# A change to a kernel

A Trainium2 kernel in raw Bass. Each change is traced through the code before it is run; then its result is given, and at the end why.

## The inputs

From the reference program:

~~~python
D_MODEL = 2048
BATCH = 1
SEQ = 256
DEPTH = 1
HEAD_DIM = 128
NSA_HEADS = 8
NSA_KV_GROUPS = 2
NSA_HEADS_PER_GROUP = NSA_HEADS // NSA_KV_GROUPS
NSA_WIDTH = NSA_HEADS * HEAD_DIM
NSA_KV = NSA_KV_GROUPS * HEAD_DIM
NSA_BRANCHES = 3
CMP_BLOCK = 32
CMP_STRIDE = 16
CMP_HIDDEN = 512
SEL_BLOCK = 64
N_SELECT = 16
WINDOW = 512
DIFF_HEADS = 4
DIFF_QK_DIM = 128
DIFF_V_DIM = 2 * DIFF_QK_DIM
DIFF_WIDTH = DIFF_HEADS * DIFF_V_DIM
MIX_WIDTH = NSA_WIDTH + DIFF_WIDTH
IN_SIZES = (NSA_WIDTH,
            NSA_KV, NSA_KV,
            NSA_KV, NSA_KV,
            NSA_KV, NSA_KV,
            NSA_HEADS * NSA_BRANCHES,
            NSA_WIDTH,
            2 * DIFF_HEADS * DIFF_QK_DIM,
            2 * DIFF_HEADS * DIFF_QK_DIM,
            DIFF_WIDTH,
            DIFF_WIDTH)
IN_WIDTH = sum(IN_SIZES)
Q_BLOCK = 128
ROPE_THETA = 10000.0
NORM_EPS = 1e-6
SUBLN_EPS = 1e-5
NEG_INF = -1e30
FORCE_SCORE = 1e9
kernel_name = 'hymba_nsa_diffattn_hybrid'
def setup_inputs(seed: int = 0) -> dict:
    key = jax.random.key(seed)
    ks = jax.random.split(key, 16)
    f32 = jnp.float32
    nrm = lambda k, shape, s: jax.random.normal(k, shape, f32) * s
    return {
        'x': nrm(ks[0], (BATCH, SEQ, D_MODEL), 1.0),
        'norm_w': 1.0 + nrm(ks[1], (DEPTH, D_MODEL), 0.01),
        'w_in': nrm(ks[2], (DEPTH, D_MODEL, IN_WIDTH), D_MODEL ** -0.5),
        'cmp_pos': nrm(ks[3], (DEPTH, CMP_BLOCK, HEAD_DIM), 0.1),
        'cmp_k_w1': nrm(ks[4], (DEPTH, CMP_BLOCK * HEAD_DIM, CMP_HIDDEN), (CMP_BLOCK * HEAD_DIM) ** -0.5),
        'cmp_k_w2': nrm(ks[5], (DEPTH, CMP_HIDDEN, HEAD_DIM), CMP_HIDDEN ** -0.5),
        'cmp_v_w1': nrm(ks[6], (DEPTH, CMP_BLOCK * HEAD_DIM, CMP_HIDDEN), (CMP_BLOCK * HEAD_DIM) ** -0.5),
        'cmp_v_w2': nrm(ks[7], (DEPTH, CMP_HIDDEN, HEAD_DIM), CMP_HIDDEN ** -0.5),
        'lam_q1': nrm(ks[8], (DEPTH, DIFF_QK_DIM), 0.1),
        'lam_k1': nrm(ks[9], (DEPTH, DIFF_QK_DIM), 0.1),
        'lam_q2': nrm(ks[10], (DEPTH, DIFF_QK_DIM), 0.1),
        'lam_k2': nrm(ks[11], (DEPTH, DIFF_QK_DIM), 0.1),
        'subln_w': 1.0 + nrm(ks[12], (DEPTH, DIFF_V_DIM), 0.01),
        'w_out': nrm(ks[13], (DEPTH, MIX_WIDTH, D_MODEL), MIX_WIDTH ** -0.5),
        'final_norm_w': 1.0 + nrm(ks[14], (D_MODEL,), 0.01),
    }
def setup_inputs(seed=0):
    import zlib
    import numpy as np
    out = dict(_drawn_inputs(seed))
    spreads = {}
    factors = {'norm_w': 8.0,
     'cmp_pos': 5.129,
     'lam_q1': 2.807,
     'lam_k1': 3.762,
     'lam_q2': 2.878,
     'subln_w': 8.0,
     'final_norm_w': 5.568}
    for name, (base, spread) in spreads.items():
        noise = np.random.default_rng([zlib.crc32(name.encode()), seed]).standard_normal(out[name].shape)
        drawn = base * np.exp(spread * noise) if base else spread * noise
        out[name] = __import__('jax').numpy.asarray(drawn.astype(out[name].dtype))
    for name, factor in factors.items():
        out[name] = (out[name] * factor).astype(out[name].dtype)
    return out
~~~

## The kernel

This version passes the check below. Parts that the changes do not touch are left out, as marked.

~~~python
from contextlib import ExitStack
import numpy as np
import concourse.bass as bass
from concourse import mybir
P = 128
D_MODEL, SEQ, HEAD = 2048, 256, 128
TT = SEQ // P
KT = D_MODEL // P
CH = 4
NB = 512
CMP_BLOCK, CMP_STRIDE, CMP_HIDDEN = 32, 16, 512
N_CMP = (SEQ - CMP_BLOCK) // CMP_STRIDE + 1
NC = 16
SCALE = float(HEAD) ** -0.5
NEG = -1e30
NORM_EPS, SUBLN_EPS = 1e-6, 1e-5
LAMBDA_INIT = 0.8 - 0.6
THETA = 10000.0
COLS = {}
_at = 0
for _n, _w in (("qa", 1024), ("kc", 256), ("vc", 256), ("ks", 256), ("vs", 256), ("kw", 256), ("vw", 256),
               ("gate", 24), ("za", 1024), ("qb", 1024), ("kb", 1024), ("vb", 1024), ("zb", 1024)):
    COLS[_n] = (_at, _w)
    _at += _w
N_GATE = 24
BLOCKS = [("kc", "vc"), ("ks", "kw"), ("vs", "vw"), ("qa", 0), ("qa", 1), ("qb", 0), ("kb", 0), ("qb", 1),
          ("kb", 1), ("vb", 0), ("vb", 1), ("za", 0), ("za", 1), ("zb", 0), ("zb", 1)]
N_IN = len(BLOCKS)
N_OUT = D_MODEL // NB
# ... lines 30 to 37 stand in the diff
LAST = {s[:2]: c for c, s in enumerate(STREAM)}
HALVED = [c for c, s in enumerate(STREAM) if s[0] not in ("ck", "cv")]
PLACE = {c: i for i, c in enumerate(HALVED)}
# ... lines 41 to 68 stand in the diff
C_N = 492
def unit_a(u):
    return u // 2, 1 + u % 2
def program(nc, stream, w_gate, xT, x, norm_w, cmp_pos, ck_w2, cv_w2, lam, subln_w, final_w, consts, out):
    f32, f32r, bf16 = mybir.dt.float32, mybir.dt.float32r, mybir.dt.bfloat16
    ALU, ACT, AX = mybir.AluOpType, mybir.ActivationFunctionType, mybir.AxisListType
    with ExitStack() as ctx:
        base = (nc.sbuf_base + 31) // 32 * 32
        top = [base]
        def region(n):
            top[0] += n
            return top[0] - n
        def sb(name, shape, dt=f32, at=None):
            n = int(np.prod(shape[1:])) * (2 if dt == bf16 else 4)
            return nc.alloc_sbuf_tensor_at(name, shape, dt, offset=region((n + 31) // 32 * 32) if at is None else at)
# ... lines 84 to 90 stand in the diff
        wlo = sb("wlo", [P, SPLIT, CH * NB], f32r)
        r1, r2, r3 = region(32768), region(16384), region(8192)
        r_e, r_p = region(6144), region(6144)
        r_s = region(8192)
        stage = sb("stage", [P, TT, NB], at=r_s)
        stage2 = sb("stage2", [P, TT, NB], at=r_s + 4096)
        sq = sb("sq", [P, D_MODEL], at=r_s)
        const = sb("const", [P, C_N])
        const16 = sb("const16", [P, 2 * P], bf16)
        small = sb("small", [P, 64])
        gate = sb("gate", [P, TT, N_GATE])
        kcmpT = sb("kcmpT", [P, 2 * NC])
        nw = sb("nw", [P, KT])
# ... lines 104 to 110 stand in the diff
        qbT = sb("qbT", [P, 8, SEQ], at=r1)
        kbT = sb("kbT", [P, 8, SEQ], at=r1 + 8192)
        vb = sb("vb_hi", [P, TT, 1024], f32r, at=r1 + 16384)
        ob = sb("ob", [P, TT, 1024], at=r1 + 24576)
        vbd = sb("vbd", [P, 2, P], at=r1 + 24576)
        pcT = sb("pcT", [P, TT, P], at=r1 + 24576 + 4096)
        cs = sb("cs", [P, TT, 8, NC], at=r1 + 24576 + 5120)
        ce = sb("ce", [P, TT, 8, NC], at=r1 + 24576 + 6144)
        fw = sb("fw", [P, D_MODEL], at=r1 + 16384)
        xTs = sb("xTs", [P, KT, SEQ], at=r2)
        warm = sb("warm", [P, P], bf16, at=r2 - 256)
        qaT = sb("qaT", [P, 8, SEQ], at=r2)
        kaT = sb("kaT", [P, 4, SEQ], at=r2 + 8192)
        va = sb("va_hi", [P, TT, NB], f32r, at=r2 + 12288)
        vb_lo = sb("vb_lo", [P, TT, 1024], f32r, at=r2)
        subw = sb("subw", [P, 2 * HEAD], at=r2 + 15360)
# ... lines 127 to 132 stand in the diff
        e0 = sb("e0", [P, 4, P], at=r_e)
        e1 = sb("e1", [P, 4, SEQ], at=r_e + 2048)
        gwf = sb("gwf", [P, KT, N_GATE], at=r_e)
        gw = sb("gw", [P, KT, 32], at=r_e + 4 * KT * N_GATE)
        pT = sb("pT_hi", [P, 3, NB], f32r, at=r_p)
        junk = sb("junk", [P, 2, NB], at=r_p)
        kvcT = sb("kvcT", [P, 4, SEQ], at=r_p)
        zT = [sb("zT0", [P, 4, SEQ], at=r1), sb("zT1", [P, 4, SEQ], at=r1 + 4096)] + [sb("zT2", [P, 4, SEQ], at=r_e)] * 2
        assert top[0] <= nc.sbuf_usable_end, (top[0], nc.sbuf_usable_end)
        cos = const[:, C_COS:C_COS + 128].rearrange("p (t d) -> p t d", t=TT)
        sin = const[:, C_SIN:C_SIN + 128].rearrange("p (t d) -> p t d", t=TT)
        ident = const[:, C_ID:C_ID + 128]
        cadd = const[:, C_CADD:C_CADD + 32].rearrange("p (t n) -> p t n", t=TT)
        c01 = const[:, C_C01:C_C01 + 32].rearrange("p (t n) -> p t n", t=TT)
        sel4 = const[:, C_SEL:C_SEL + 32]
        parity = const[:, C_HM:C_HM + 2]
        half = const[:, C_HALF:C_HALF + 4]
        ident16, mask16 = const16[:, 0:P], const16[:, P:2 * P]
        rstd, nrstd, ssq = small[:, 0:2], small[:, 2:4], small[:, 4:6]
        nmax, sums, coef = small[:, 6:14], small[:, 14:22], small[:, 22:30]
        nlam, lamd = small[:, 30:31], small[:, 32:34]
        ssb, rsb = small[:, 34:38], small[:, 38:42]
        ssy, rsy = small[:, 42:50], small[:, 50:52]
        ssyt, ssyl = small[:, 52:54], small[:, 54:58]
        posT = sb("posT", [P, CMP_BLOCK])
        cstat = sb("cstat", [P, 2, TT * 8])
        assert top[0] <= nc.sbuf_usable_end, (top[0], nc.sbuf_usable_end)
        def bank(name, n=1):
            return ctx.enter_context(nc.psum_tensor(name, [P, n, NB] if n > 1 else [P, NB], f32))
        acc = [bank(f"acc{i}") for i in range(3)]
        S = bank("S", 3)
# ... lines 164 to 170 left out
        raw_in = [sem(f"raw_in{i}") for i in range(RAW)]
        row_in = [sem(f"row_in{i}") for i in range(ROW_RAW)]
# ... lines 173 to 176 left out
        nw_in, warm_ready, x_in, const_in, subw_in, fw_in, w2_in, gw_in, lam_in = (
            sem(n) for n in ("nw_in", "warm_ready", "x_in", "const_in", "subw_in", "fw_in", "w2_in", "gw_in", "lam_in"))
        h_hi, h_lo = sem("h_hi"), sem("h_lo")
        first_hi, first_lo = sem("first_hi"), sem("first_lo")
        x_squared, rstd_steps, tables = sem("x_squared"), sem("rstd_steps"), sem("tables")
# ... lines 182 to 184 left out
        kvc_turned, kvc_taken = sem("kvc_turned"), sem("kvc_taken")
        heads_turned, z_turned = sem("heads_turned"), sem("z_turned")
        mask_ready = sem("mask_ready")
        blk_zero, blk_sum = sem("blk_zero"), sem("blk_sum")
        hid_done, hid_taken, hid_turned, hid_act = (sem(n) for n in ("hid_done", "hid_taken", "hid_turned", "hid_act"))
        cmp_out, kcmp_ready, vbd_ready = sem("cmp_out"), sem("kcmp_ready"), sem("vbd_ready")
        gw_ready, g_done, g_taken, g_turned, g_exp = (
            sem(n) for n in ("gw_ready", "g_done", "g_taken", "g_turned", "g_exp"))
        lam_sums, lam_exp = sem("lam_sums"), sem("lam_exp")
        scores_done, max_ready, exp_done, probs_ready = (
            sem(n) for n in ("scores_done", "max_ready", "exp_done", "probs_ready"))
        probs_turned, pT_hi_ready, pT_lo_ready, pv_done, o_taken = (
            sem(n) for n in ("probs_turned", "pT_hi_ready", "pT_lo_ready", "pv_done", "o_taken"))
        cs_done, cs_masked, cs_shift, ce_done, pc_ready, pc_turned, pcT_ready, pc_taken = (
            sem(n) for n in ("cs_done", "cs_masked", "cs_shift", "ce_done", "pc_ready", "pc_turned", "pcT_ready", "pc_taken"))
        ob_squared, ob_rstd, ob_ready = (sem(n) for n in ("ob_squared", "ob_rstd", "ob_ready"))
        zb_ready, mix_f, mix_hi, mix_lo = (sem(n) for n in ("zb_ready", "mix_f", "mix_hi", "mix_lo"))
        y_squared, yw_ready, y_sum, y_rstd, y_out_s, y_out_v = (
            sem(n) for n in ("y_squared", "yw_ready", "y_sum", "y_rstd", "y_out_s", "y_out_v"))
        y_half, y_last, yw_last, half_done = (sem(n) for n in ("y_half", "y_last", "yw_last", "half_done"))
        stored, vstep, pstep = sem("stored"), sem("vstep"), sem("pstep")
        READERS = {b: "v" for b in range(N_IN + N_OUT)}
        READERS.update({0: "vs", 2: "sv", 9: "sv", 10: "sv", 11: "s", 12: "s", 13: "s", 14: "s"})
        def reads(engine, uses):
            return sum(engine in READERS[n // TT] for n in range(uses))
# ... lines 210 to 215 stand in the diff
        def turned(b):
            return SQ // 2 * ROPE.index(b)
        def ends(c):
            return c in LAST.values()
        def wait_used(eng, c):
            if c in (K_END, V_END):
                eng.wait_ge(hid_done, 1 + (STREAM[c][0] == "cv"))
            elif ends(c):
                eng.wait_ge(acc_done, TT * (block_of(c) + 1))
            else:
                eng.wait_ge(chunk_used, sum(not ends(i) for i in range(c + 1)))
        def firsts(c, k):
            return sum(c2 < c or (c2 == c and k2 <= k) for c2, k2, n in W_PIECES if k2 + n < CH)
        def x_piece(eng, p):
            k, n = X_PIECES[p]
            eng.dma_start(xTs[:, k:k + n, :], xT[:, k:k + n, :]).then_inc(xT_in[p], 16)
        block = ctx.enter_context(nc.Block())
        @block.sync
        def _(sp):
            for i, (c, k, n) in enumerate(W_PIECES):
                if (c, k) in ((0, 0), (2, 0)):
                    x_piece(sp, 0 if c == 0 else 3)
                sp.dma_start(raw[:, c, k * NB:(k + n) * NB], stream[c, :, k * NB:(k + n) * NB]).then_inc(w_in[i], 16)
            x_piece(sp, 4)
            x_piece(sp, 5)
            for c in LOADS:
                if c in ROW_PLACE:
# ... lines 243 to 249 stand in the diff
                sp.wait_ge(lo_ready, n - RAW + 1)
                if c == RELOAD:
                    sp.wait_ge(pv_done, TT * N_UNITS)
                    sp.dma_start(x_nat[:, :, :], x.rearrange("(t p) d -> p t d", p=P)).then_inc(x_in, 16)
                sp.dma_start(raw[:, n % RAW, :], stream[c, :, :]).then_inc(raw_in[n % RAW], 16)
                if RAW < c <= RAW + TT:
                    t = c - RAW - 1
                    sp.dma_start(x_nat[:, t, :], x[t * P:(t + 1) * P, :]).then_inc(x_in, 16)
            for n in (1, 0, 2, 3):
                if n:
                    sp.wait_ge(y_out_v, n)
                else:
                    sp.wait_ge(y_out_s, 1)
                sp.dma_start(out[0:P, n * NB:(n + 1) * NB], x_nat[:, 0, n * NB:(n + 1) * NB]).then_inc(stored, 16)
            sp.wait_ge(y_out_v, N_OUT)
            sp.wait_ge(y_out_s, TT)
            sp.dma_start(out[P:2 * P, 0:2 * NB], x_nat[:, 1, 0:2 * NB]).then_inc(stored, 16)
            sp.wait_ge(stored, 16 * (N_OUT + 2))
        @block.gpsimd
        def _(pool):
            def link(ins):
                link.n += 1
                ins.then_inc(pstep, 1)
                pool.wait_ge(pstep, link.n)
            link.n = 0
# ... lines 275 to 284 left out
            pool.wait_ge(x_squared, TT)
# ... lines 286 to 303 left out
            for b in ROPE:
# ... lines 305 to 326 left out
        def _(act):
# ... lines 328 to 332 left out
            def split_hi(c):
                n = PLACE[c]
                act.wait_ge(raw_in[n % RAW], 16 * (n // RAW))
                wait_used(act, HALVED[n - SPLIT])
                act.activation(whi[:, n % SPLIT, :], raw[:, n % RAW, :], ACT.Copy).then_inc(hi_ready, 1)
            def split_hi_piece(i):
                c, k, n = W_PIECES[i]
                act.wait_ge(w_in[i], 16)
                if c >= SPLIT and k == 0:
                    wait_used(act, c - SPLIT)
                act.activation(whi[:, c % SPLIT, k * NB:(k + n) * NB], raw[:, c, k * NB:(k + n) * NB], ACT.Copy)\
                    .then_inc(hi_ready if k + n == CH else first_hi, 1)
            def h_hi_piece(k):
                act.activation(hT[0][:, k, :], xTs[:, k, :], ACT.Copy, scale=nw[:, k:k + 1]).then_inc(h_hi, 1)
            def x_hi(c, i):
                if c in H_AT:
                    k = CH * H_AT[c] + i
                    for p, (k0, _) in enumerate(X_PIECES):
# ... lines 351 to 353 left out
            def start(c):
                for i in range(CH):
                    x_hi(c, i)
                    for p, (c2, k2, _) in enumerate(W_PIECES):
# ... lines 358 to 376 left out
            def take_hid(k):
                act.wait_ge(hid_done, k + 1)
# ... lines 379 to 457 left out
            act.dma_start(posT[:, :], cmp_pos).then_inc(const_in, 16)
            start(1)
            def take(c, t):
                for b in (2, 9, 10):
                    if c == LAST["in", b]:
                        take_v(b, t)
                for b in range(11, N_IN):
                    if c == LAST["in", b]:
                        silu_z(b, t)
            for c in range(N_CHUNKS):
                take(c - 1, 1)
                for u in range(N_UNITS):
                    if c == UNIT_AT[u] + 4:
                        take_pT(u)
                if c + 2 < 4:
                    start(c + 2)
                elif c in PLACE and PLACE[c] + 2 < len(HALVED):
                    for i in range(CH):
                        x_hi(c + 2, i)
                    split_hi(HALVED[PLACE[c] + 2])
                if c == 4:
                    act.dma_start(gwf[:, :, :], w_gate).then_inc(gw_in, 16)
                if c == HEADS_AT[0] + 1:
                    take_kvc()
# ... lines 482 to 488 stand in the diff
                        if t:
                            act.wait_ge(x_squared, t)
                        act.activation(sq[:, :], x_nat[:, t, :], ACT.Square, accum_out=ssq[:, t:t + 1])\
                            .then_inc(x_squared, 1)
                if c == 6:
                    act.wait_ge(rstd_steps, 2)
                    take_vc()
                if c == GATE_AT + 1:
                    act.wait_ge(g_done, 1)
                    act.activation(gT[:, :], O[:, 1, 0:SEQ], ACT.Copy).then_inc(g_taken, 1)
                if c == GATE_TURN + 1:
                    act.wait_ge(g_turned, 1)
# ... lines 501 to 506 stand in the diff
                    take_hid(0)
                if c == HID_TURN[0] + 1:
                    silu_hid(0)
                if c == KEYS_AT + 1:
                    act.wait_ge(cmp_out, 1)
# ... lines 512 to 523 stand in the diff
                for u in range(N_UNITS):
                    if c == UNIT_AT[u] + 1:
                        exps(u)
                if c == UNIT_AT[1] + 5:
                    take_oa(0)
                if c == UNIT_AT[3] + 5:
                    take_oa(1)
                for u in range(N_A, N_UNITS):
                    if c == UNIT_AT[u] + 5:
                        square_ob(u)
                if c == UNIT_AT[5]:
                    act.wait_ge(pv_done, TT * N_A)
                    act.dma_start(subw[:, :], subln_w.partition_broadcast(P)).then_inc(subw_in, 16)
                if c == UNIT_AT[-1] + 6:
                    act.wait_ge(pv_done, TT * N_UNITS)
                    act.dma_start(fw[:, :], final_w.partition_broadcast(P)).then_inc(fw_in, 16)
                for b in range(11, N_IN):
                    if c == MIX_AT[b]:
                        mix_hi_part(b)
                for n in range(N_OUT - 1):
                    if c == LAST["out", n] + 2:
                        for t in range(TT):
                            square_y(n, t)
                take(c, 0)
            for t in range(TT):
# ... lines 549 to 555 left out
        def _(dve):
# ... lines 557 to 562 left out
            def split_lo(c):
                n = PLACE[c]
                dve.wait_ge(hi_ready, n + 1)
                dve.tensor_tensor(wlo[:, n % SPLIT, :], raw[:, n % RAW, :], whi[:, n % SPLIT, :].bitcast(f32), ALU.subtract)\
                    .then_inc(lo_ready, 1)
            def x_lo(c, i):
                if c in H_AT:
                    k = CH * H_AT[c] + i
# ... lines 571 to 573 left out
            def start(c):
                for i in range(CH):
                    x_lo(c, i)
                    for c2, k2, n in W_PIECES:
                        if (c2, k2) == (c, i):
                            last = k2 + n == CH
# ... lines 580 to 584 left out
                            dve.tensor_tensor(wlo[:, c % SPLIT, at], raw[:, c, at], whi[:, c % SPLIT, at].bitcast(f32),
# ... lines 586 to 589 left out
            def rope(b, t):
                n = ROPE.index(b)
# ... lines 592 to 595 left out
                if n > 1:
                    dve.wait_ge(heads_turned, turned(ROPE[n - 1]))
# ... lines 598 to 617 left out
            def turn_heads(b, rows):
                n = ROPE.index(b)
                if rows[0] == 0:
# ... lines 621 to 623 left out
                    if b == 5:
                        dve.wait_ge(hid_done, 2)
# ... lines 626 to 648 left out
            def take_v_lo(b, t):
# ... lines 650 to 652 left out
                if b == 2:
                    dve.wait_ge(x_squared, TT)
# ... lines 655 to 729 left out
            def take(c, t):
                for b in ROPE[1:]:
                    if c == LAST["in", b]:
                        rope(b, t)
                for b in (2, 9, 10):
                    if c == LAST["in", b]:
                        take_v_lo(b, t)
                for n in range(N_OUT - 1):
                    if c == LAST["out", n]:
# ... lines 739 to 741 left out
            for c in range(N_CHUNKS):
                take(c - 1, 1)
                if c == LAST["in", Z[-1]] + 1:
                    gate_ob(Z[-1])
                    turn_z(Z[-1], range(0, 2))
                if c == VALUES_AT + 1:
# ... lines 748 to 760 left out
                    dve.wait_ge(tables, 2 * TT)
                    for t in range(TT):
                        rope(0, t)
                if c + 2 < 4:
                    start(c + 2)
                elif c in PLACE and PLACE[c] + 2 < len(HALVED):
                    for i in range(CH):
                        x_lo(c + 2, i)
                    split_lo(HALVED[PLACE[c] + 2])
                if c + 2 == RELOAD:
                    dve.wait_ge(x_in, 16 * TT + 16)
                if c == LAST["in", Z[-1]] + 2:
                    turn_z(Z[-1], range(2, 4))
                for k, w in enumerate(("ck", "cv")):
                    if c == (8, 13)[k]:
                        dve.wait_ge(kvc_taken, TT)
                        dve.wait_ge(blk_zero, 2)
                        src = bass.AP(kvcT, kvcT[:, 2 * k:2 * k + 2, :].offset,
                                      [list(kvcT[:, :, :].ap[0]), [1, CMP_BLOCK], [SEQ, 2], [CMP_STRIDE, N_CMP]])
                        dve.tensor_tensor(blkf[w][:, :, :, 0:N_CMP], src,
                                          posT[:, :].unsqueeze(2).unsqueeze(3).to_broadcast([P, CMP_BLOCK, 2, N_CMP]),
                                          ALU.add).then_inc(blk_sum, 1)
                if c == 7:
                    dve.wait_ge(gw_in, 16)
                    dve.wait_ge(blk_zero, 3)
# ... lines 786 to 792 stand in the diff
                    dve.tensor_reduce(lamd, lamp[:, :, :], AX.X, ALU.add).then_inc(lam_sums, 1)
                if c == GATE_TURN + 2:
# ... lines 795 to 800 stand in the diff
                    cst = cs[:, :, :, :].rearrange("p t h n -> p (t h) n")
                    dve.wait_ge(cs_done, TT)
                    for t in range(TT):
                        dve.tensor_tensor(cs[:, t, :, :], S[:, 0, t * P:(t + 1) * P].rearrange("p (h n) -> p h n", h=8),
                                          cadd[:, t:t + 1, :].to_broadcast([P, 8, NC]), ALU.add).then_inc(cs_masked, 1)
                    dve.wait_ge(cs_masked, TT)
# ... lines 807 to 813 stand in the diff
                    link(dve.reciprocal(cstat[:, 1, :], cstat[:, 0, :]))
                    c3 = cstat[:, 1, :].rearrange("p (t h) -> p t h", t=TT)
                    g0 = gate[:, :, :].rearrange("p t (h b) -> p t h b", b=3)[:, :, :, 0]
                    link(dve.tensor_tensor(c3, c3, g0, ALU.mult))
                    for t in range(TT):
                        last = dve.tensor_tensor(ce[:, t, :, :], ce[:, t, :, :], c01[:, t:t + 1, :].to_broadcast([P, 8, NC]),
                                                 ALU.mult)
                    link(last)
                    dve.tensor_tensor(cet, cet, cstat[:, 1, :].unsqueeze(2).to_broadcast([P, TT * 8, NC]), ALU.mult)\
                        .then_inc(pc_ready, 1)
                for u in range(N_UNITS):
                    if c == UNIT_AT[u] + 1:
                        maxes(u)
                    if c == UNIT_AT[u] + 2:
                        (weights if u < N_A else weights_b)(u)
                for u in range(N_A, N_UNITS):
                    if c == UNIT_AT[u] + 5:
                        take_ob(u)
                for b in ROPE[1:]:
                    if c == HEADS_AT[b]:
                        turn_heads(b, range(0, 2))
                    if c == HEADS_AT[b] + 1:
                        turn_heads(b, range(2, 4))
                for b in Z:
                    if c == Z_AT[b] and b < Z[-1]:
# ... lines 839 to 880 left out
        def _(pe):
            shared = {"units": 0, "pT": 0}
            def products(c, tiles=(0, 1)):
                kind, _, j = STREAM[c]
# ... lines 885 to 887 left out
                s = PLACE[c] % SPLIT
                if c in H_AT:
                    pe.wait_ge(h_hi, CH * (j + 1))
                    pe.wait_ge(h_lo, CH * (j + 1))
# ... lines 892 to 896 left out
                for t in tiles:
# ... lines 898 to 901 left out
                    for i in range(CH):
                        k = CH * j + i
# ... lines 904 to 915 left out
            def last_products(c, t):
                n, s = TT * block_of(c) + t, PLACE[c] % SPLIT
                banks_free()
                for h, (to, first, done) in enumerate(((acc_bank(n)[:, 0:NB // 2], False, half_done),
                                                       (S[:, 0, 0:NB // 2], True, acc_done))):
                    at = slice(h * NB // 2, (h + 1) * NB // 2)
                    for i in range(CH):
                        k = CH * STREAM[c][2] + i
                        xh, xl = (m[:, k % 8, t * P:(t + 1) * P] for m in mixT[k // 8])
                        wh, wl = (w[:, s, i * NB:(i + 1) * NB][:, at] for w in (whi, wlo))
                        pe.matmul(to, xh, wh, start=first and i == 0, stop=False)
                        pe.matmul(to, xh, wl, start=False, stop=False)
                        last = pe.matmul(to, xl, wh, start=False, stop=k == KT - 1)
                    last.then_inc(done, 1)
            def first_products(c):
                _, b, j = STREAM[c]
                for i in range(CH):
                    k = CH * j + i
                    piece = [(c2, k2, n) for c2, k2, n in W_PIECES if (c2, k2) == (c, i)]
                    wh, wl = (w[:, c % SPLIT, i * NB:(i + 1) * NB] for w in (whi, wlo))
                    xh, xl = ([h[:, k, t * P:(t + 1) * P] for t in range(TT)] for h in hT)
                    pe.wait_ge(h_hi, k + 1)
                    for _, k2, n in piece:
                        pe.wait_ge(hi_ready if k2 + n == CH else first_hi, c + 1 if k2 + n == CH else firsts(c, k2))
                    for t in range(TT):
                        pe.matmul(acc_bank(TT * b + t), xh[t], wh, start=k == 0, stop=False)
                    pe.wait_ge(h_lo, k + 1)
                    for t in range(TT):
                        pe.matmul(acc_bank(TT * b + t), xl[t], wh, start=False, stop=False)
                    for _, k2, n in piece:
                        pe.wait_ge(lo_ready if k2 + n == CH else first_lo, c + 1 if k2 + n == CH else firsts(c, k2))
                    for t in range(TT):
                        last = pe.matmul(acc_bank(TT * b + t), xh[t], wl, start=False, stop=False)
                last.then_inc(chunk_used, 1)
            def products_cmp(c):
# ... lines 951 to 963 stand in the diff
                if shared["units"]:
                    pe.wait_ge(exp_done, 8 * shared["units"])
                if shared["pT"]:
                    pe.wait_ge(pT_lo_ready, 3 * shared["pT"])
            def turn_kvc():
                pe.wait_ge(const_in, 32)
                for t in range(TT):
                    pe.wait_ge(rope_ready, t + 1)
                    pe.wait_ge(acc_read["s"], t + 1)
                    for h in range(4):
                        last = pe.transpose(S[:, 1 + t, h * P:(h + 1) * P], stage[:, t, h * P:(h + 1) * P], ident)
                    last.then_inc(kvc_turned, 1)
            def gate_products():
                pe.wait_ge(gw_ready, 1)
                for k in range(KT):
                    i = k % 4
                    last = pe.matmul(O[32 * i:32 * (i + 1), 1, 0:SEQ], gw[:, k, :], xTs[:, k, :], start=k < 4,
                                     stop=k >= KT - 4, tile_position=(0, 32 * i))
                last.then_inc(g_done, 1)
            def turn_gates():
                pe.wait_ge(g_taken, 1)
                pe.wait_ge(kvc_taken, TT)
                banks_free()
                for t in range(TT):
# ... lines 988 to 1016 left out
            def cmp_scores(t):
                if t == 0:
                    banks_free()
                    pe.wait_ge(kcmp_ready, 1)
                    pe.wait_ge(heads_turned, turned(4))
                for h in range(8):
                    for i in range(4):
                        last = pe.matmul(S[32 * i:32 * (i + 1), 0, (8 * t + h) * NC:(8 * t + h + 1) * NC],
                                         qaT[:, h, t * P + 32 * i:t * P + 32 * (i + 1)],
                                         kcmpT[:, (h // 4) * NC:(h // 4 + 1) * NC], start=True, stop=True,
                                         tile_position=(0, 32 * i))
                last.then_inc(cs_done, 1)
            def turn_cmp():
                banks_free()
                pe.wait_ge(pc_ready, 1)
                for t in range(TT):
                    last = pe.transpose(S[:, 0, t * P:(t + 1) * P], ce[:, t, :, :].rearrange("p h n -> p (h n)"), ident)
                last.then_inc(pc_turned, 1)
            def scores(u):
                if u < N_A:
                    g, br = unit_a(u)
                    maps = [(qaT[:, 4 * g + i, :], kaT[:, 2 * (br - 1) + g, :]) for i in range(4)]
                else:
                    maps = [(qbT[:, 4 * m + 2 * (u - N_A) + h, :], kbT[:, 4 * m + 2 * (u - N_A) + h, :])
                            for m in range(2) for h in range(2)]
# ... lines 1042 to 1047 stand in the diff
                    for i, (q, k) in enumerate(maps):
                        dst = S[:, 0, i * P:(i + 1) * P] if t == 0 else S[:, 1 + i // 2, (i % 2) * SEQ:(i % 2 + 1) * SEQ]
                        last = pe.matmul(dst, q[:, t * P:(t + 1) * P], k[:, 0:w], start=True, stop=True)
                    last.then_inc(scores_done, 1)
                shared["units"] = u + 1
# ... lines 1053 to 1060 stand in the diff
                for k, (t, kt) in enumerate(((0, 0), (1, 0), (1, 1))):
                    n = 4 if a else 2
                    pe.wait_ge(probs_ready, before + n * (t + 1))
                    e = e0 if t == 0 else e1
                    for i in range(n):
                        last = pe.transpose(S[:, k, i * P:(i + 1) * P], e[:, i, kt * P:(kt + 1) * P], ident)
                    last.then_inc(probs_turned, 1)
                shared["pT"] = u + 1
            def pv_a(u):
                g, br = unit_a(u)
                first, lastu = u % 2 == 0, u % 2 == 1
                if u == 0:
                    pe.wait_ge(vbd_ready, 1)
                    pe.wait_ge(acc_read["v"], reads("v", TT * 3))
                if u == 2:
                    pe.wait_ge(o_taken, TT)
                for t in range(TT):
                    for kt in range(t + 1):
                        pe.wait_ge(pT_lo_ready, 3 * u + t + kt + 1)
                        vh, vl = (v[:, kt, (2 * (br - 1) + g) * P:(2 * (br - 1) + g + 1) * P] for v in (va, va_lo))
                        pe.matmul(O[:, t, :], vh, pT[:, t + kt, :], start=first and kt == 0, stop=False)
                        pe.matmul(O[:, t, :], vh, pT_lo[:, t + kt, :], start=False, stop=False)
                        last = pe.matmul(O[:, t, :], vl, pT[:, t + kt, :], start=False, stop=False)
                    if first:
                        last.then_inc(pv_done, 1)
                if lastu:
                    pe.wait_ge(pcT_ready, 1)
                    for n, (t, i) in enumerate(((0, 0), (1, 2), (0, 1), (1, 3), (0, 2), (1, 0), (0, 3), (1, 1))):
# ... lines 1089 to 1112 left out
                            pe.matmul(dst, ph, vh, start=kt == 0, stop=False)
                            pe.matmul(dst, ph, vl, start=False, stop=False)
                            last = pe.matmul(dst, pl, vh, start=False, stop=kt == t)
                    last.then_inc(pv_done, 1)
            pe.wait_ge(warm_ready, 1)
            for i in range(WARM_UP):
                pe.matmul(acc_bank(0)[:, 0:P], warm[:, :], warm[:, :], start=True, stop=True)
            for c in range(N_CHUNKS - SPLIT):
                if STREAM[c][0] in ("ck", "cv"):
                    products_cmp(c)
                else:
                    products(c)
                if c == HEADS_AT[0]:
                    turn_kvc()
                if c == GATE_AT:
                    gate_products()
                if c == GATE_TURN:
                    turn_gates()
                for k in range(2):
                    if c == HID_TURN[k]:
                        turn_hid(k)
                if c == CMP_SCORES_AT:
                    for t in range(TT):
                        cmp_scores(t)
                if c == KEYS_AT:
# ... lines 1138 to 1144 stand in the diff
                        turn_probs(u)
                    if c == UNIT_AT[u] + 4:
                        (pv_a if u < N_A else pv_b)(u)
                for u in range(N_UNITS):
                    if c == UNIT_AT[u]:
                        scores(u)
            for t in range(TT):
                for c in range(N_CHUNKS - SPLIT, N_CHUNKS - t):
                    products(c, (t,))
            last_products(N_CHUNKS - 1, 1)
def _tables():
    f = np.float32
    pos = np.arange(SEQ, dtype=f)
    inv = f(THETA) ** (-np.arange(0, HEAD, 2, dtype=f) / f(HEAD))
    ang = (pos[:, None] * inv[None, :]).astype(f)
    c = np.zeros((P, C_N), f)
    rows = lambda a: a.reshape(TT, P, -1).transpose(1, 0, 2).reshape(P, -1)
    c[:, C_COS:C_COS + 128] = rows(np.cos(ang))
    c[:, C_SIN:C_SIN + 128] = rows(np.sin(ang))
    c[:, C_ID:C_ID + P] = np.eye(P, dtype=f)
    n = np.arange(NC)
    seen = (n * CMP_STRIDE + CMP_BLOCK - 1 <= np.arange(SEQ)[:, None]) & (n < N_CMP)
    c[:, C_CADD:C_CADD + 32] = rows(np.where(seen, 0.0, NEG).astype(f))
    c[:, C_C01:C_C01 + 32] = rows(seen.astype(f))
    c[:, C_SEL:C_SEL + 32] = np.tile(np.eye(32, dtype=f), (4, 1))
# ... lines 1170 to 1172 left out
def kernel(x, norm_w, w_in, cmp_pos, cmp_k_w1, cmp_k_w2, cmp_v_w1, cmp_v_w2, lam_q1, lam_k1, lam_q2, lam_k2,
# ... lines 1174 to 1178 left out
    def cols(name, part=None):
        at, w = COLS[name]
        return w_in[:, at:at + w] if part is None else w_in[:, at + part * NB:at + (part + 1) * NB]
    def chunks(w):
        return w.reshape(-1, CH, P, NB).transpose(0, 2, 1, 3).reshape(-1, P, CH * NB)
    parts = {("in", b): chunks(np.concatenate([cols(s[0]), cols(s[1])], axis=1) if isinstance(s[1], str) else cols(*s))
             for b, s in enumerate(BLOCKS)}
    parts["ck", 0], parts["cv", 0] = chunks(a(cmp_k_w1)[0]), chunks(a(cmp_v_w1)[0])
    parts.update({("out", n): chunks(w_out[:, n * NB:(n + 1) * NB]) for n in range(N_OUT)})
    tiles = lambda w: a(w.reshape(-1, P, w.shape[-1]).transpose(1, 0, 2))
    arrays = {
        "stream": a(np.stack([parts[k, b][j] for k, b, j in STREAM])),
# ... lines 1191 to 1197 left out
        "lam": a(np.stack([a(v)[0] for v in (lam_q1, lam_k1, lam_q2, lam_k2)])),
# ... lines 1199 to 1208 left out
~~~

## The check

Each version is built for the chip and then run in the instruction-level simulator with its race detector on. The run must end, and the outputs must be finite and agree with the reference within bounds. A version can fail by a data race, a semaphore race, a deadlock, NaN or inf, wrong values, a read of memory that it has not written, or a refusal by the build. The simulator fills memory that was never written with NaN and refuses most reads of bytes that still belong to an earlier tile.

## Change 1, to the kernel above

~~~diff
--- before.py
+++ after.py
@@ -30,8 +30,9 @@
 _in = [("in", b, j) for b in range(N_IN) for j in range(KT // CH)]
 _cmp = [(w, 0, j) for w in ("ck", "cv") for j in range(CMP_BLOCK // CH)]
 STREAM = [("in", b, j) for b, j in ((0, 0), (1, 0), (0, 1), (1, 1), (0, 2), (0, 3), (1, 2), (1, 3))] + _in[8:9]
-for _i in range(0, 16, 2):
-    STREAM += _in[9 + max(_i - 1, 0):10 + _i] + _cmp[_i:_i + 2]
+for _i in range(0, 16, 4):
+    STREAM += _in[9 + max(_i - 3, 0):10 + _i] + _cmp[_i:_i + 4]
+STREAM += _in[22:24]
 STREAM += _in[24:]
 STREAM += [("out", n, j) for n in range(N_OUT) for j in range(KT // CH)]
 N_CHUNKS = len(STREAM)
@@ -41,28 +42,29 @@
 ROWS = [c for c, s in enumerate(STREAM) if s[0] in ("ck", "cv")]
 ROW_PLACE = {c: i for i, c in enumerate(ROWS)}
 ROPE = [0, 1, 3, 4, 5, 6, 7, 8]
-HEADS_AT = {b: {0: 7, 5: LAST["in", b] + 3}.get(b, LAST["in", b] + 2) for b in ROPE}
+HEADS_AT = {b: {0: 7}.get(b, LAST["in", b] + 2) for b in ROPE}
 Z = [11, 12, 13, 14]
 Z_AT = {b: LAST["in", b] + 1 for b in Z}
 MIX_AT = {b: LAST["in", b] + (2 if b == 14 else 3) for b in Z}
 Q_BLOCKS = (3, 4, 5, 7)
 SQ = 32
-GATE_AT, GATE_TURN = 9, 13
-CMP_SCORES_AT = 42
+GATE_AT, GATE_TURN = 9, 17
+CMP_SCORES_AT, CMP_PROBS_AT = 39, 42
 UNIT_AT = [40, 44, 48, 52, 56, 60]
 N_UNITS = len(UNIT_AT)
 N_A = 4
 K_END, V_END = LAST["ck", 0], LAST["cv", 0]
-HID_TURN, KEYS_AT, VALUES_AT = (K_END + 2, CMP_SCORES_AT), K_END + 6, CMP_SCORES_AT + 1
+HID_TURN, KEYS_AT, VALUES_AT = (K_END + 4, CMP_SCORES_AT), K_END + 12, CMP_SCORES_AT + 2
+LAM_AT = V_END + 2
 H_AT = {0: 0, 2: 1, 4: 2, 5: 3}
 W_PIECES = [(0, i, 1) for i in range(4)] + [(c, i, 2) for c in (1, 2, 3) for i in (0, 2)]
 X_PIECES = [(0, 1), (1, 1), (2, 2), (4, 4), (8, 4), (12, 4)]
 WARM_UP = 40
 RELOAD = 72
-RAW, SPLIT, ROW_RAW = 4, 3, 2
-LOADS = HALVED[RAW:9] + ROWS[:ROW_RAW]
+RAW, SPLIT, ROW_RAW = 4, 3, 4
+LOADS = HALVED[RAW:9] + ROWS[:2] + HALVED[9:12] + ROWS[2:4]
 for _i in range(0, len(ROWS), ROW_RAW):
-    _n = sum(c < ROWS[_i] for c in HALVED) + RAW + 1
+    _n = sum(c < ROWS[_i] for c in HALVED) + RAW + 2
     LOADS += [c for c in HALVED[:_n] if c >= RAW and c not in LOADS] + ROWS[_i + ROW_RAW:_i + 2 * ROW_RAW]
 LOADS += [c for c in HALVED[RAW:] if c not in LOADS]
 C_COS, C_SIN, C_ID, C_CADD, C_C01, C_SEL, C_HM, C_HALF = 0, 128, 256, 384, 416, 448, 480, 488
@@ -84,7 +86,7 @@
         r_x = region(4 * TT * D_MODEL)
         x_nat = sb("x_nat", [P, TT, D_MODEL], at=r_x)
         pT_lo = sb("pT_lo", [P, 3, NB], f32r, at=r_x)
-        va_lo = sb("va_lo", [P, TT, NB], f32r, at=r_x + 4 * 3 * NB)
+        va_lo = sb("va_lo", [P, TT, NB], f32r, at=r_x + 12288)
         hT = [sb("hT_hi", [P, KT, SEQ], f32r), sb("hT_lo", [P, KT, SEQ], f32r)]
         raw = sb("raw", [P, RAW, CH * NB])
         whi = sb("whi", [P, SPLIT, CH * NB], f32r)
@@ -104,7 +106,8 @@
         r1b = r1 + 16896
         blkf = {"ck": sb("kblkf", [P, CMP_BLOCK, 2, NC], at=r1b), "cv": sb("vblkf", [P, CMP_BLOCK, 2, NC], at=r1 + 24576)}
         hid = sb("hid", [P, CMP_HIDDEN], at=r1 + 28672)
-        row_raw = sb("row_raw", [P, ROW_RAW, CH * NB], at=r1)
+        row_raw = sb("row_raw", [P, 2, CH * NB], at=r1)
+        row_x = sb("row_x", [P, 6 * NB], at=r_x)
         hidT = sb("hidT", [P, 4, 2 * NC], at=r1b + 2048)
         hidT8 = sb("hidT8", [P, 4, 8, NC], at=r1b + 2560)
         gT = sb("gT", [P, SEQ], at=r1b + 4608)
@@ -127,6 +130,7 @@
         mixT = [[sb("mixA_hi", [P, 8, SEQ], f32r, at=r2), sb("mixA_lo", [P, 8, SEQ], f32r, at=r2 + 8192)],
                 [sb("mixB_hi", [P, 8, SEQ], f32r, at=r1), sb("mixB_lo", [P, 8, SEQ], f32r, at=r1 + 8192)]]
         w2 = {"ck": sb("w2k", [P, 4, HEAD], at=r3), "cv": sb("w2v", [P, 4, HEAD], at=r3 + 2048)}
+        row_3 = sb("row_3", [P, 2 * NB], at=r3 + 4096)
         lamv = sb("lamv", [P, 4, HEAD], at=r3 + 4096)
         lamp = sb("lamp", [P, 2, HEAD], at=r3 + 6144)
         oaT = sb("oaT", [P, TT, 8, P], at=r3)
@@ -210,6 +214,15 @@
         def values(b, t):
             at = slice(0, NB) if b == 2 else slice((b - 9) * NB, (b - 8) * NB)
             return [m[:, t, at] for m in ((va, va_lo) if b == 2 else (vb, vb_lo))]
+        def row_parts(c):
+            n = ROW_PLACE[c] % ROW_RAW
+            if n < 2:
+                return [row_raw[:, n, :]]
+            return [row_x[:, 0:4 * NB]] if n == 2 else [row_x[:, 4 * NB:], row_3[:, :]]
+        def row_of(c, i):
+            parts = row_parts(c)
+            n = CH // len(parts)
+            return parts[i // n][:, i % n * NB:(i % n + 1) * NB]
         def block_of(c):
             kind, b, _ = STREAM[c]
             return b if kind == "in" else N_IN + b
@@ -243,7 +256,12 @@
                     m = ROW_PLACE[c]
                     if m >= ROW_RAW:
                         wait_used(sp, ROWS[m - ROW_RAW])
-                    sp.dma_start(row_raw[:, m % ROW_RAW, :], stream[c, :, :]).then_inc(row_in[m % ROW_RAW], 16)
+                    if m == 2:
+                        sp.wait_ge(x_squared, TT)
+                    parts = row_parts(c)
+                    w = CH * NB // len(parts)
+                    for i, part in enumerate(parts):
+                        sp.dma_start(part, stream[c, :, i * w:(i + 1) * w]).then_inc(row_in[m % ROW_RAW], 16)
                     continue
                 n = PLACE[c]
                 sp.wait_ge(hi_ready, n - RAW + 1)
@@ -482,7 +500,6 @@
                 if c == 7:
                     act.dma_start(w2["ck"][:, :, :], ck_w2).then_inc(w2_in, 16)
                     act.dma_start(w2["cv"][:, :, :], cv_w2).then_inc(w2_in, 16)
-                    act.dma_start(lamv[:, :, :], lam.partition_broadcast(P)).then_inc(lam_in, 16)
                 if c == 5:
                     act.wait_ge(x_in, 16 * TT)
                     for t in range(TT):
@@ -501,6 +518,7 @@
                     for t in range(TT):
                         act.activation(gate[:, t, :], S[:, 1, 32 * t:32 * t + N_GATE], ACT.Exp, scale=nrstd[:, t:t + 1])\
                             .then_inc(g_exp, 1)
+                if c == LAM_AT + 8:
                     act.wait_ge(lam_sums, 1)
                     act.activation(lamd, lamd, ACT.Exp).then_inc(lam_exp, 1)
                 if c == K_END + 1:
@@ -512,12 +530,15 @@
                     act.activation(kcmpT[:, :], O[:, 0, P:P + 2 * NC], ACT.Copy).then_inc(kcmp_ready, 1)
                 if c == V_END + 1:
                     take_hid(1)
+                if c == LAM_AT:
+                    act.wait_ge(hid_done, 2)
+                    act.dma_start(lamv[:, :, :], lam.partition_broadcast(P)).then_inc(lam_in, 16)
                 if c == HID_TURN[1] + 1:
                     silu_hid(1)
                 if c == CMP_SCORES_AT + 2:
                     act.wait_ge(cs_shift, 1)
                     act.activation(ce[:, :, :, :], cs[:, :, :, :], ACT.Exp).then_inc(ce_done, 1)
-                if c == CMP_SCORES_AT + 5:
+                if c == CMP_PROBS_AT + 5:
                     act.wait_ge(pc_turned, 1)
                     act.activation(pcT[:, :, :], S[:, 0, 0:SEQ].rearrange("p (t q) -> p t q", t=TT), ACT.Copy)\
                         .then_inc(pcT_ready, 1)
@@ -786,7 +807,7 @@
                     dve.wait_ge(nw_in, 16)
                     dve.tensor_tensor(gw[:, :, 0:N_GATE], gwf[:, :, :], nw[:, :].unsqueeze(2).to_broadcast([P, KT, N_GATE]),
                                       ALU.mult).then_inc(gw_ready, 1)
-                if c == 11:
+                if c == LAM_AT + 7:
                     dve.wait_ge(lam_in, 16)
                     lv = lamv[:, :, :].rearrange("p (m s) d -> p m s d", m=2)
                     link(dve.tensor_tensor(lamp[:, :, :], lv[:, :, 0, :], lv[:, :, 1, :], ALU.mult))
@@ -795,6 +816,7 @@
                     dve.wait_ge(g_exp, TT)
                     link(dve.tensor_scalar(gate[:, :, :], gate[:, :, :], 1.0, None, ALU.add))
                     link(dve.reciprocal(gate[:, :, :], gate[:, :, :]))
+                if c == LAM_AT + 11:
                     dve.wait_ge(lam_exp, 1)
                     link(dve.scalar_tensor_tensor(nlam, lamd[:, 1:2], -LAMBDA_INIT, lamd[:, 0:1], ALU.add, ALU.subtract))
                 if c == CMP_SCORES_AT + 1:
@@ -807,7 +829,7 @@
                     link(dve.tensor_reduce(cstat[:, 0, :], cst[:, :, 0:N_CMP], AX.X, ALU.max))
                     dve.tensor_tensor(cst, cst, cstat[:, 0, :].unsqueeze(2).to_broadcast([P, TT * 8, NC]), ALU.subtract)\
                         .then_inc(cs_shift, 1)
-                if c == CMP_SCORES_AT + 3:
+                if c == CMP_PROBS_AT:
                     cet = ce[:, :, :, :].rearrange("p t h n -> p (t h) n")
                     dve.wait_ge(ce_done, 1)
                     link(dve.tensor_reduce(cstat[:, 0, :], cet[:, :, 0:N_CMP], AX.X, ALU.add))
@@ -951,13 +973,13 @@
                 kind, _, j = STREAM[c]
                 k = 0 if kind == "ck" else 1
                 m = ROW_PLACE[c]
-                pe.wait_ge(row_in[m % ROW_RAW], 16 * (m // ROW_RAW + 1))
+                pe.wait_ge(row_in[m % ROW_RAW], 16 * len(row_parts(c)) * (m // ROW_RAW + 1))
                 if j == 0:
                     pe.wait_ge(blk_sum, k + 1)
                 for i in range(CH):
                     last = pe.matmul(O[32 * i:32 * (i + 1), k, :],
                                      blkf[kind][:, CH * j + i, :, :].rearrange("p g n -> p (g n)"),
-                                     row_raw[:, m % ROW_RAW, i * NB:(i + 1) * NB], start=j == 0, stop=j == CMP_BLOCK // CH - 1,
+                                     row_of(c, i), start=j == 0, stop=j == CMP_BLOCK // CH - 1,
                                      tile_position=(0, 32 * i))
                 last.then_inc(hid_done if ends(c) else chunk_used, 1)
             def banks_free():
@@ -1042,6 +1064,7 @@
                 banks_free()
                 if u == 0:
                     pe.wait_ge(g_exp, TT)
+                    pe.wait_ge(cs_masked, TT)
                 pe.wait_ge(heads_turned, turned({0: 3, 1: 3, 2: 4, 3: 4}.get(u, 8)))
                 for t in range(TT):
                     w = (t + 1) * P
@@ -1053,8 +1076,6 @@
             def turn_probs(u):
                 a = u < N_A
                 banks_free()
-                if u == 0:
-                    pe.wait_ge(cs_masked, TT)
                 if u == 1:
                     pe.wait_ge(pcT_ready, 1)
                 before = sum(8 if v < N_A else 4 for v in range(u))
@@ -1138,7 +1159,7 @@
                     cmp_keys()
                 if c == VALUES_AT:
                     cmp_values()
-                if c == CMP_SCORES_AT + 4:
+                if c == CMP_PROBS_AT + 4:
                     turn_cmp()
                 for u in range(N_UNITS):
                     if c == UNIT_AT[u] + 3:
~~~

### Trace

1. The hunks in order.
- STREAM: compression rows come in fours instead of pairs, with `_in[22:24]` appended.
- Constants: HEADS_AT for block 5, GATE_TURN 17, CMP_SCORES_AT 39, new CMP_PROBS_AT 42, HID_TURN, KEYS_AT, VALUES_AT, LAM_AT, ROW_RAW 4, LOADS.
- SBUF: `va_lo` moves to r_x+12288; `row_raw` is fixed at 2 slots; new `row_x` (r_x, 12288 B) and `row_3` (r3+4096, 4096 B).
- New `row_parts` and `row_of`; SP row loads wait on x_squared at m == 2 and may be two DMAs.
- ACT: lamv load and lam exp move; the pcT copy is tied to CMP_PROBS_AT. DVE: lam product, nlam and compressed probabilities move.
- PE: row wait and operand; the cs_masked wait moves from turn_probs(0) to scores(0); turn_cmp is tied to CMP_PROBS_AT.

2. STREAM by hand. Positions 0-8 are unchanged. i=0: in9 at 9, ck0-3 at 10-13. i=4: in10-13 at 14-17, ck4-7 at 18-21. i=8: in14-17 at 22-25, cv0-3 at 26-29. i=12: in18-21 at 30-33, cv4-7 at 34-37. Then in22-23 at 38-39 and in24 at 40. No chunk is lost or doubled, and everything from 40 on keeps its place. LAST: b2 15, b3 23, b4 31, b5 39. K_END 21, V_END 37, so HID_TURN (25, 39), KEYS_AT 33, VALUES_AT 41, LAM_AT 39. HEADS_AT: b3 25, b4 33, b5 41, b6 45.

3. Can SP starve PE under the new LOADS? HALVED is 0-9, 14-17, 22-25, 30-33, 38 on. First come chunks 4-8, rows 0-1, then indices 9-11, then rows 2-3. Index 11 waits lo_ready 8, the split of index 7, done in DVE iteration 5; its ACT half needs only chunk 4 used. Row 2 waits `x_squared` = 2, incremented in ACT iteration 5 after x_in 32, and those x loads are issued with chunks 5 and 6, earlier on SP. No row is needed before PE chunk 10, so there is no cycle.

Middle trip, _i=4: _n = 14+6 = 20, indices 16-19, then rows 8-11. Index 19 waits lo_ready 16, the split of index 15 in iteration 17, needing chunk 16 used. Rows 4-7, needed at 18-21, were issued already. Row 11 waits row 7, which is K_END, hence hid_done 1. _i=8: _n = 24; index 23 needs iteration 25, before rows 12-15 serve 34-37. Last, _i=12: _n = 28, no more rows. The order never asks for something later than itself.

4. Row counts. Slot 3 gets two DMAs of 16 each per use; PE waits `16 * len(row_parts(c)) * (m // ROW_RAW + 1)`: m=3 gives 32, m=7 64, m=15 128. Could a later use's increments satisfy an earlier wait? Row m+4 is issued only after `wait_used(sp, ROWS[m - ROW_RAW])`, and the full count is asked for. Closed. `row_of(c, i)` for slot 3: n=2, parts 0,0,1,1, offsets 0,512; the DMA halves are i*1024. They agree. Operands stay f32 SBUF, 512 wide.

5. Is row_x safe over x_nat? x_nat is 16384 B; row_x takes 0-12288, va_lo 12288-16384, so they are disjoint. x_nat's printed early reader is the Square, which increments x_squared; SP waits for 2 before the first row_x write, and row 3 follows on the same queue. va_lo's writer also waits `dve.wait_ge(x_squared, TT)`. pT_lo (0-6144) overlaps row_x, but unit 0's pT comes from transposes at chunk 43, behind the last row matmul at 37; the Trainium skill (TensorE) says matmuls complete in program order. RELOAD waits pv_done.

6. Is row_3 safe? r3 holds w2 at 0-4096, lamv at 4096-6144, lamp at 6144-7168. The lamv load left c == 7; it is now at 39 behind `act.wait_ge(hid_done, 2)`, past every row_3 read. lamp is written at DVE 46 after lam_in. oaT covers all of r3: take_oa(0) is ACT 49, and ACT at 47 waited lam_sums, incremented by the reduction that reads lamp. w2's last user is cmp_values at 41. Clean.

7. The lambda chain: DVE 46 sums, ACT 47 exp, DVE 50 nlam, first consumer weights_b at 58. ACT 47 also holds the pcT copy that PE turn_probs(1) at 47 awaits. DVE 46 needs lam_in and ACT 45 work only; no loop forms.

8. Gates: turn_gates at PE 17, exp at ACT 18, DVE at 19. S bank 1 was used by turn_kvc, guarded by `pe.wait_ge(kvc_taken, TT)`. gate is read at DVE 42. O bank 1 with the gate sums is taken at ACT 10, and `g_taken` is awaited at PE 17, before cv rows write bank 1 at 26.

9. Compressed scores at 39. PE runs turn_hid(1) then cmp_scores. It waits turned(4) = 48: blocks 1, 3, 4, turned by DVE 34. cs (r1+29696) overlaps hid (r1+28672 to 30720): cs is written after cs_done, raised behind turn_hid(1) on PE. DVE 40 reads S bank 0, and scores(0) at 40 writes S bank 0 after the new `pe.wait_ge(cs_masked, TT)`. DVE 40 needs PE only up to 39: rope(5,1) and cs_done. Hence no deadlock.

10. ce: cs_shift DVE 40, ACT exp 41, probabilities DVE 42, turn_cmp PE 46 with `pc_ready`, pcT ACT 47. vbd is written from DVE 42 over blkf cv, whose last read is chunk 37. pcT overlaps hid, read at 39.

11. qbT overlays row_raw: turn_heads(5) at 41 keeps `dve.wait_ge(hid_done, 2)`. rope(5) at 39 waits b4's turn (33-34); rope(6) at 43 waits b5's (41-42). Blocks 2 to 3 and 3 to 4 are now adjacent, as 9 to 10 are; the accumulator waits are left out, but the readers run in iterations LAST and LAST+1, whose needs lie before PE's next block.

12. Where does turn_hid(1) write PSUM? Formerly cmp_values at 43, on PE, preceded turn_probs(0); now scores(0) at 40 comes ahead of cmp_values at 41. If the transposes landed in S, scores(0) could overrun silu_hid(1) at ACT 40. The body is left out. The kcmp copy reads `O[:, 0, P:P + 2 * NC]`, whose offset P leaves columns 0-127 for turned hiddens, which points to O. O's next printed writer, pv_a(0), waits vbd_ready. Nothing printed turns this into a fault.

13. Weighing: no printed line gives a failure. The riskiest new access is row_x over x_nat, closed by `sp.wait_ge(x_squared, TT)`; next is scores(0) over S bank 0, closed by the moved cs_masked wait. The residue is the unseen turn_hid and cmp_values. The forecast is a pass.

Verdict before the run: it passes the check (chance of passing: 83 in 100).

### Result

The version passed the check.

## Why change 1 passed

A near version failed with a data race:

~~~text
PsumBankConflict: PSUM bank conflict (core 0): PE WRITE(S) and the earlier DVE READ(S) both use PSUM bank 3, partitions 0-31, and nothing orders them: the earlier instruction is DVE instruction #141 and engine PE is only synchronized with DVE instructions through #135.
Prior Instruction I-1250 : DVE TensorTensor out=[dt.float32@cs_80_set+128:[[256, 128], [1, 128]]] in=[dt.float32@S_set+128:[[1536, 128], [1, 128]], dt.float32@const_60_set+400:[[492, 128], [0, 8], [1, 16]]] op=AluOpType.add  update:S[cs_masked]++1
[cut]
~~~

From that version to this one:

~~~diff
--- before.py
+++ after.py
@@ -1065,4 +1065,5 @@
                 if u == 0:
                     pe.wait_ge(g_exp, TT)
+                    pe.wait_ge(cs_masked, TT)
                 pe.wait_ge(heads_turned, turned({0: 3, 1: 3, 2: 4, 3: 4}.get(u, 8)))
                 for t in range(TT):
@@ -1076,6 +1077,4 @@
                 a = u < N_A
                 banks_free()
-                if u == 0:
-                    pe.wait_ge(cs_masked, TT)
                 if u == 1:
                     pe.wait_ge(pcT_ready, 1)
~~~

The easiest place to break was S bank 0. `CMP_SCORES_AT` moved from 42 to 39, while unit 0's scores stay at chunk 40. So `cmp_scores` now fills S bank 0 one chunk before `scores(0)` writes `S[:, 0, i * P:(i + 1) * P]` there. Between the two, DVE must read the bank in `dve.tensor_tensor(cs[:, t, :, :], S[:, 0, t * P:(t + 1) * P]...`, which increments `cs_masked` once per t.

In the old order `scores(0)` at 40 came before `cmp_scores` at 42, and the next printed PE write to S was `turn_probs(0)` at 43, where the wait stood. With the order reversed the wait is needed in `scores(0)`, where this version has `pe.wait_ge(cs_masked, TT)`.

The near version differs only in leaving that wait in `turn_probs`. Its message names a PE write to S in bank 3, the earlier DVE read with input `S_set+128` and `update:S[cs_masked]++1`, and says PE is synchronized with DVE only through #135, short of #141. The offset 128 is the t = 1 read, the second `cs_masked` increment. That the PE write is a matmul of `scores(0)` is likely from the printed order of PE's loop; the part of the message shown does not name its instruction.

The rule is in the message and the PSUM skill page: two engines on one bank and quadrant must be ordered.

On a chip. No chip run of this version is shown, and a pass in the simulator leaves that open.

The trace in hindsight. Step 9 decided it: it found DVE reading S bank 0 at 40, `scores(0)` writing it at 40, and the moved wait between them; the near version's run confirms that this wait is load-bearing. Step 13 ranked it second, behind `row_x` over `x_nat`. One clause of step 7 is false: DVE 46 does not need only `lam_in` and ACT 45 work, because before the lambda product it runs `split_lo`, whose `dve.wait_ge(hi_ready, n + 1)` needs the `split_hi` of ACT 46. ACT 46 comes before the `lam_sums` wait at ACT 47, so the step's conclusion that no loop forms still stands. The recounts agree: K_END 21, V_END 37, HID_TURN (25, 39), KEYS_AT 33, VALUES_AT 41, LAM_AT 39, slot 3 waits 32, 64 and 128. Step 12 rested on a left-out body (`turn_hid`) and a guess from the column offset P; step 11 on left-out accumulator waits. The pass settles both doubts for the simulator only.

To carry over. When a change moves one producer of a PSUM bank ahead of another in the same engine's schedule, check that the wait on the bank's reader now stands before the new next writer, not the old one.
